# A change to a kernel

A Trainium2 kernel in raw Bass. Each change is traced through the code before it is run; then its result is given, and at the end why.

## The inputs

From the reference program:

~~~python
D_MODEL = 1024
BATCH = 1
SEQ = 512
DEPTH = 2
A_HEADS = 4
A_DK = 128
A_DV = 128
A_KD = A_HEADS * A_DK
A_WIDTH = A_HEADS * A_DV
A_CHUNK = 64
B_Q_HEADS = 8
B_KV_HEADS = 2
B_HEAD_DIM = 64
B_WIDTH = B_Q_HEADS * B_HEAD_DIM
B_KV_WIDTH = B_KV_HEADS * B_HEAD_DIM
WINDOW = 128
ROPE_DIM = B_HEAD_DIM // 4
ROPE_THETA = 500000.0
AB_IN_WIDTH = 2 * A_KD + 2 * A_WIDTH + B_WIDTH + 2 * B_KV_WIDTH
AB_OUT_WIDTH = A_WIDTH + B_WIDTH
POOL_WINDOWS = (2, 4, 8, 16)
POOL_GROUPS = 4
POOL_GROUP = D_MODEL // POOL_GROUPS
D_FF = 2816
CONV_WIDTH = 3
N_EVEN = (DEPTH + 1) // 2
N_ODD = DEPTH // 2
ALPHA = (2.0 * DEPTH) ** 0.25
BETA = (8.0 * DEPTH) ** -0.25
LN_EPS = 1e-5
RMS_EPS = 1e-6
F32 = jnp.float32
GRID_W = 64
CTX_LEN = 256
N_EVEN_2 = (DEPTH + 1) // 2
N_ODD_2 = DEPTH // 2
EPS = 1e-6
RWKV_HEAD = 64
RWKV_HEADS = (3 * D_MODEL // 4) // RWKV_HEAD
RWKV_W = RWKV_HEADS * RWKV_HEAD
LORA_W = 64
LORA_A = 64
FOUR_GROUPS = 4
FOUR_W = D_MODEL - RWKV_W
MIX_W = RWKV_W + FOUR_W
def setup_inputs(seed=0):
    out = dict(first_inputs(seed))
    for name, value in second_inputs(seed + 1).items():
        if name != "x":
            out[name + "_2"] = value
    return out
def setup_inputs(seed=0):
    import zlib
    import numpy as np
    out = dict(_drawn_inputs(seed))
    spreads = {}
    factors = {'hgrn_norm_g': 8.0,
     'attn_sinks': 8.0,
     'pool_scale': 8.0,
     'ffn_conv_b': 7.052,
     'ev_w2_2': 5.269,
     'ev_lnx_b_2': 4.407}
    for name, (base, spread) in spreads.items():
        noise = np.random.default_rng([zlib.crc32(name.encode()), seed]).standard_normal(out[name].shape)
        drawn = base * np.exp(spread * noise) if base else spread * noise
        out[name] = __import__('jax').numpy.asarray(drawn.astype(out[name].dtype))
    for name, factor in factors.items():
        out[name] = (out[name] * factor).astype(out[name].dtype)
    return out
~~~

## The kernel

This version passes the check below. Parts that the changes do not touch are left out, as marked.

~~~python
from contextlib import ExitStack
import math
import numpy as np
import concourse.bass as bass
from concourse import mybir
F32 = mybir.dt.float32
I32 = mybir.dt.int32
ALU = mybir.AluOpType
ACT = mybir.ActivationFunctionType
AX = mybir.AxisListType
P = 128
D = 1024
DT = D // P
T = 512
TC = 256
TA = T + TC
# ... lines 17 to 22 left out
AH = 4
BH, BD = 8, 64
RT = 6
# ... lines 26 to 30 left out
CH = 128
LEVELS = 7
# ... lines 33 to 37 left out
    ("norm_pre", 16), ("norm_post", 16),
    ("mu", 20), ("rw", 9 * RT),
    ("decay", 16),
]
CONSTS = [("ident", P), ("ones", P), ("eps", 5)]
FIRST_CONSTS = [
# ... lines 44 to 50 stand in the diff
    ("ax_cos", T), ("ax_sin", T), ("swap64", P), ("incl_up", P), ("strict_low", P),
]
DFT = [("c512", 4 * T), ("s512", 4 * T), ("c256", 2 * TC), ("s256", 2 * TC), ("f64", 2 * P)]
def offsets(items):
    at, out = 0, {}
# ... lines 56 to 65 left out
def constants():
    p = np.arange(P)
    t = {}
    t["ident"] = np.eye(P)
# ... lines 70 to 72 left out
    for m in range(P):
        if m % 64 < 8:
            perm[m + 8, m] = 1
        elif m % 64 < 16:
# ... lines 77 to 82 left out
    t["type4"] = (p[:, None] % 4 == np.arange(4)[None])
    t["type2"] = (p[:, None] % 2 == np.arange(2)[None])
# ... lines 85 to 87 left out
        same = p[:, None] // n == p[None] // n
        low[:, m] = same & (p[:, None] % n >= n // 2) & (p[None] % n < n // 2)
    t["up"] = low.transpose(2, 1, 0).reshape(P, -1)
    k = np.arange(256)
    rel = p[:, None] + 128 - k[None]
    t["band"] = np.where((rel >= 0) & (rel < 128), 0.0, -1e30)
    w = np.array(POOL_WINDOWS)[:, None]
    t["pool_fix"] = np.broadcast_to((w / np.minimum(np.arange(16)[None] + 1, w)).reshape(1, -1), (P, 64))
# ... lines 96 to 102 stand in the diff
    c0, c1, cr = (np.concatenate([np.asarray(t[n], np.float32) for n, _ in group], 1) for group in (CONSTS, FIRST_CONSTS, RW_CONSTS))
    q = {"swap64": t["swap64"], "incl_up": p[:, None] <= p[None], "strict_low": p[:, None] > p[None]}
    q["dist_f"] = np.maximum(p[None] - p[:, None], 0)
    q["dist_b"] = np.maximum(p[:, None] - p[None], 0)
    q["pos1"] = np.broadcast_to(p[None] + 1, (P, P))
    q["pos1r"] = np.broadcast_to(P - p[None], (P, P))
# ... lines 109 to 113 left out
    q["ax_cos"] = np.concatenate([np.cos(ang), np.cos(ang)])
    q["ax_sin"] = np.concatenate([-np.sin(ang), np.sin(ang)])
    c2 = np.concatenate([np.asarray(q[n], np.float32) for n, _ in CONSTS2], 1)
# ... lines 117 to 127 left out
PE, DVE, ACTE, POOL = "pe_done", "dve_done", "act_done", "pool_done"
# ... lines 129 to 140 left out
        self.ps = ctx.enter_context(nc.psum_tensor("ps", [P, 8, 512], F32))
# ... lines 142 to 144 left out
    def says(self, key, *event):
        self.count[key] += 1
        self.mark(key, *event)
        return self.sems[key], 1
# ... lines 149 to 152 left out
    def mark(self, key, *event):
        if event:
            assert event not in self.events, event
            self.events[event] = (key, self.count[key])
    def when(self, *event):
        key, value = self.known.get(event, (PE, 1))
        assert value > 0, event
        return self.sems[key], value
    def now(self, key):
        return self.sems[key], self.count[key]
    def at(self, name, shape, place=None):
# ... lines 164 to 177 left out
        at, size = P_AT[name]
        return self.par[:, at + a:at + a + (size - a if n is None else n)]
    def c(self, name, a=0, n=None):
        at, size = C_AT[name]
        return self.cst[:, at + a:at + a + (size - a if n is None else n)]
    def f(self, name, a=0, n=None):
        at, size = C1_AT[name]
        return self.cst1[:, at + a:at + a + (size - a if n is None else n)]
    def r(self, name, a=0, n=None):
        at, size = R_AT[name]
        return self.rwc[:, at + a:at + a + (size - a if n is None else n)]
# ... lines 189 to 196 left out
def flat_ps(k, bank, n):
    return flat(k.ps[:, bank:bank + 2, :])[:, 0:n]
# ... lines 199 to 363 left out
def rows_dve(k, st, name, gate, sq, between, bank=lambda n: n % 4):
    v, R, XA = k.nc.vector, k.R, k.XA
    for n in range(DT):
# ... lines 367 to 370 left out
        if n == 3:
            v.wait_ge(*k.now(DVE))
            v.tensor_tensor(sq[:, 0:2, :], R[:, 0:2, :], R[:, 2:4, :], ALU.add).then_inc(*k.says(DVE, st, "half"))
        if n == 4:
            v.wait_ge(*k.when(st, "half sum"))
# ... lines 376 to 382 left out
        if n == 6:
# ... lines 384 to 386 left out
            v.tensor_tensor(sq[:, 0:2, :], sq[:, 0:2, :], sq[:, 4:6, :], ALU.add).then_inc(*k.says(DVE, st, "squares added"))
# ... lines 388 to 399 left out
def rows_hook(k, st, name, sq, kt):
    pe, ones = k.nc.tensor, k.c("ones")
    def hook(n, b, kk):
        if n == 5 and kk == 0:
            pe.wait_ge(*k.when(st, "half"))
            for j in range(2):
                mm = pe.matmul(k.ps[:, C_BANK, :], ones, sq[:, j, :], start=(j == 0), stop=(j == 1))
            mm.then_inc(*k.says(PE, st, "half sum"))
        if n == DT - 1 and kk == 3 * kt // 4:
# ... lines 409 to 412 left out
            pe.wait_ge(*k.when(st, "squares added"))
# ... lines 414 to 480 left out
    bank, s = PRODUCT_AT[j]
    return k.ps[:, 4 * (n % 2) + bank, s * HALF:(s + 1) * HALF]
def left_sums_dve(k, l, n):
    v, A, S = k.nc.vector, left_blocks(k, l, n), k.LS[n % 2]
# ... lines 485 to 489 left out
    v.tensor_tensor(S[:, 2, :, :], A[0, 0], A[1, 0], ALU.subtract).then_inc(*k.says(DVE))
    settled(k, v.tensor_tensor(S[:, 0, :, :], A[1, 0], A[1, 1], ALU.add))
    settled(k, v.tensor_tensor(S[:, 1, :, :], S[:, 0, :, :], A[0, 0], ALU.subtract))
    v.tensor_tensor(S[:, 3, :, :], A[0, 1], S[:, 1, :, :], ALU.subtract).then_inc(*k.says(DVE, "left sums", l, n))
# ... lines 494 to 502 left out
def ffn_pe(k, l):
# ... lines 504 to 506 left out
    for n in range(FT):
        g = k.slab(f"w_up{l}", n)
        A, S, R = left_blocks(k, l, n), k.LS[n % 2], k.RS4
# ... lines 510 to 556 left out
def ffn_act(k, l):
# ... lines 558 to 561 left out
    for n in range(FT):
# ... lines 563 to 565 left out
        a.copy(k.P1[:, n % 2, :], product(k, n, 1)).then_inc(*k.says(ACTE, "first product", l, n))
# ... lines 567 to 607 left out
    sums = rows_hook(k, st, name, k.down_sq, FT)
# ... lines 609 to 637 left out
NCH = T // CH
# ... lines 639 to 647 left out
        mm = pe.matmul(k.ps[:, bank, :], wv[:, kk, (i % 2) * P:(i % 2 + 1) * P], k.H[:, kk, 0:T], start=(kk == 0), stop=(kk == DT - 1))
# ... lines 649 to 651 left out
def ab_tile_act(k, tile, bank):
    a = k.nc.scalar
    a.wait_ge(*k.when("ab mm", tile))
    a.copy(k.Z[:, Z_OF[tile], :], k.ps[:, bank, :]).then_inc(*k.says(ACTE, "ab kept", tile))
def window_values_pe(k, bank):
# ... lines 657 to 661 left out
    mm.then_inc(*k.says(PE, "window values mm"))
    k.mark(PE, "slab used", g)
def window_values_act(k, bank):
    a = k.nc.scalar
    a.wait_ge(*k.when("window values mm"))
    a.copy(k.VB[:].rearrange("p t n -> p (t n)"), k.ps[:, bank, :]).then_inc(*k.says(ACTE, "window values"))
# ... lines 668 to 674 left out
        mm = pe.matmul(k.ps[:, 4 + t, 0:256], k.H[:, kk, t * P:(t + 1) * P], wv[:, kk, :], start=(kk == 0), stop=(kk == DT - 1))
# ... lines 676 to 691 left out
    raw, lb, one = k.p("lb_raw"), k.lbs[:, 0, :], k.lbs[:, 1, :]
# ... lines 693 to 753 left out
def level_gaps_dve(k, m):
    v, E = k.nc.vector, k.E[m % 2]
    half = 1 << m
# ... lines 757 to 769 left out
def level_kept_dve(k, m):
    v = k.nc.vector
    v.wait_ge(*k.when("level mm", m))
    scores = k.ps[:, 0:AH, :].rearrange("p h (c t) -> p (h c) t", t=CH)
    out = k.ATT[:].rearrange("p h (c t) -> p (h c) t", t=CH)
    mask = (k.f("up", m * P, P) if m < LEVELS else k.c("ident")).unsqueeze(1).broadcast_to([P, AH * NCH, CH])
# ... lines 776 to 826 left out
        rows, bank = slice(64 * r, 64 * r + 64), 4 + 2 * r
# ... lines 828 to 831 left out
def block_turn_pe(k, b):
    pe, e0 = k.nc.tensor, key_start(b) // P
    S = k.SM[b % 2]
# ... lines 835 to 840 left out
        bank = 4 + 2 * r
# ... lines 842 to 849 left out
        rows, bank = slice(64 * r, 64 * r + 64), 4 + 2 * r
# ... lines 851 to 856 left out
def block_maximum_dve(k, b):
    v, ks = k.nc.vector, key_start(b)
    w = 256 - ks
    S = k.SM[b % 2]
# ... lines 861 to 879 left out
    S, st = k.SM[b % 2], k.stats[:, b % 2, :, :]
# ... lines 881 to 893 left out
        v.tensor_scalar(k.DG[:, g, :], k.c("ident"), den[:, g:g + 1], None, ALU.mult).then_inc(*k.says(DVE))
# ... lines 895 to 898 left out
        bank = 4 + 2 * r
# ... lines 900 to 906 left out
        rows, bank = slice(64 * r, 64 * r + 64), 4 + 2 * r
        a.wait_ge(*k.when("attention mm", b, r))
        at = T + (b % 2) * P
# ... lines 910 to 979 left out
        mm = pe.matmul(o, k.VA[:, c, h * P:(h + 1) * P], k.ATT[:, h, c * CH:(c + 1) * CH], start=True, stop=(c == 0))
# ... lines 981 to 985 left out
    at = slice(c * CH, (c + 1) * CH)
# ... lines 987 to 1017 left out
        v.tensor_tensor(k.H[:, h, 0:T], k.E[1][:, h, :], k.B[:, h, :], ALU.mult).then_inc(*k.says(DVE, "mixed", h))
def mixer1_pe(k):
    pe = k.nc.tensor
    for j, bank in enumerate((0, 1, 4, 5)):
# ... lines 1022 to 1166 left out
def ab_out_pe(k):
    pe, st = k.nc.tensor, ("norm", 0, 0)
    sums = rows_hook(k, st, "ab_out", k.sq, DT)
# ... lines 1170 to 1182 left out
    for s in range(2):
        for kk in range(4):
            if s == 0:
                pe.wait_ge(*k.when("mixed", kk))
# ... lines 1187 to 1278 left out
    mm = pe.matmul(k.ps[:, MEAN_BANK, :], ones, k.R[:, r, :], start=(n == 0), stop=(n == DT - 1))
# ... lines 1280 to 1282 left out
    mm = pe.matmul(k.ps[:, SQUARE_BANK, :], ones, k.pool_sq[:, r, :], start=(n == 0), stop=(n == DT - 1))
# ... lines 1284 to 1365 left out
    mm = pe.matmul(k.ps[:, PRE_BANK, :], k.c("ones"), (k.sq, k.sq2)[layer][:, kk, :], start=(kk == 0), stop=(kk == DT - 1))
# ... lines 1367 to 1404 left out
def out_rstd_act(k, st, parts, bank=OUT_BANK):
# ... lines 1406 to 1427 left out
        mm = k.nc.tensor.matmul(k.ps[:, 2 * (n % 2) + b, 0:tn], wv[:, kk, (n % 2) * P:(n % 2 + 1) * P], k.O[:, kk, t0:t0 + tn],
                                start=(start and kk == depth[0]), stop=(stop and kk == depth[-1]))
    return mm
def last_head_pe(k):
# ... lines 1432 to 1436 left out
    pe.wait_ge(*k.when("out added", p))
# ... lines 1438 to 1443 left out
def even_out_pe(k):
    pe, st, ones = k.nc.tensor, EVEN_POST, k.c("ones")
    pe.wait_ge(*k.when("head done", RT - 1))
    for n in range(DT):
# ... lines 1448 to 1450 left out
        for b in range(2):
            if n < 2:
                mm = even_out_part_pe(k, n, b, (RT - 1,), False, True)
            elif n == DT - 1 and b == 1:
                even_out_part_pe(k, n, b, range(5), True, False)
                pe.wait_ge(*k.when(st, "squares added", 5))
# ... lines 1457 to 1547 left out
CK = 64
NK = TA // CK
NU = 2 * NK
SLOTS = 32
# ... lines 1552 to 1562 left out
def half(h):
    return slice(64 * h, 64 * h + 64)
# ... lines 1565 to 1570 left out
def mix_dve(k, out, pc, pl, s, *event):
# ... lines 1572 to 1582 left out
    more(ol[:, :-GRID_W], pl[:, GRID_W:], 4).then_inc(*k.says(DVE, "mixed", *event))
# ... lines 1584 to 1597 left out
        mm = k.nc.tensor.matmul(k.ps[:, bank + n, 0:tn], lhsT, rhs[:, t0:t0 + tn], start=True, stop=True)
# ... lines 1599 to 1648 left out
def walk_ready_dve(k):
# ... lines 1650 to 1652 left out
    for b in range(2):
        v.tensor_copy(k.TT[:, :, 32 * b:32 * b + 1], k.r("ident64")[:, 32 * b:32 * b + 1].unsqueeze(1).broadcast_to([P, NU, 1])).then_inc(*k.says(DVE))
    v.memset(k.ZH[:], 0.0).then_inc(*k.says(DVE, "rwkv ready"))
def even_in_act(k):
    a = k.nc.scalar
    for j in range(2):
        a.wait_ge(*k.when("tile", f"FOUR{j}"))
        a.copy(k.FOUR[:, j, 0:TC], k.ps[:, 4 + 2 * j, 0:TC]).then_inc(*k.says(ACTE))
        a.copy(k.FOUR[:, j, TC:TA], k.ps[:, 5 + 2 * j, :]).then_inc(*k.says(ACTE, "four", j))
    a.wait_ge(*k.when("mixed", "WL"))
# ... lines 1663 to 1674 left out
    at, n = F_AT[name]
# ... lines 1676 to 1706 left out
def channel_dft_act(k):
    a = k.nc.scalar
    for t in range(TA // P):
        a.wait_ge(*k.when("channel dft", t))
        a.copy(k.PQ[:, t, :, :], k.ps[:, t % 2, :].rearrange("p (a n) -> p a n", a=2)).then_inc(*k.says(ACTE, "channel dft kept", t))
def time_dft_act(k):
    act = k.nc.scalar
    for a in range(2):
        for b, (c, s, t0, tn, u0) in enumerate(FPARTS):
            act.wait_ge(*k.when("time dft", a, b))
            act.copy(k.O[:, RT + a, t0:t0 + tn], k.ps[:, b, 0:tn]).then_inc(*k.says(ACTE, "fourier", a, b))
def lora_bank(q, what, d):
    if q == 0:
        return {"decay": (0, 6), "rate": (2, 0)}[what][d]
    return {"decay": (2, 4), "rate": (6, 0)}[what][d]
def lora_free_pe(k, q, what, d):
    pe = k.nc.tensor
    if q == 0:
# ... lines 1725 to 1731 stand in the diff
        pe.wait_ge(*k.when("bonus", q - 1))
    elif q > 1:
        pe.wait_ge(*k.when("head centred", q - 2))
def lora_pe(k, q):
    k.nc.tensor.wait_ge(*k.when("w2a2", q))
    for j, (what, src) in enumerate((("decay", k.WL), ("rate", k.AL))):
        for d in range(2):
            lora_free_pe(k, q, what, d)
            wide_mm(k, lora_bank(q, what, d), k.ws[half(d), j, :], src[half(d), :], what + " mm", q, d)
def lora_act(k, q):
    a = k.nc.scalar
    for what, to_of, name, w in (("decay", k.LW, "decay sigmoid", 0), ("rate", k.A, "rate", 2)):
        for d in range(2):
            a.wait_ge(*k.when(what + " mm", q, d))
            if q:
                a.wait_ge(*k.when("end of operands", q - 1))
                a.wait_ge(*k.when("by token mm", q - 1, 5))
            for to, at in TOKENS[d]:
                ins = a.activation(to_of[:, d, to], flat_ps(k, lora_bank(q, what, d), TA)[:, at], ACT.Sigmoid, bias=rw(k, q, w + d))
# ... lines 1751 to 1777 left out
    key_squares_pe(k, q)
    pe.wait_ge(*k.when("rate", q, 0))
    tile_pe(k, f"v{q}", 6)
def last_tiles_pe(k):
    pe = k.nc.tensor
# ... lines 1783 to 1789 stand in the diff
    F, LW, AR, G = k.F[:, d, :], k.LW[:, d, :], k.AR[q % 2][:, d, :, :, :], k.GS[:, d, :]
    v.wait_ge(*k.when("decay sigmoid", q, d))
    if q:
        v.wait_ge(*k.when("by token mm", q - 1, 5))
    settled(k, v.tensor_tensor_scan(F, k.r("scan64"), LW, 0.0, ALU.mult, ALU.add))
    mid, end = by_chunk(F)[:, :, 31:32], by_chunk(F)[:, :, CK - 1:CK]
    v.tensor_tensor(G.unsqueeze(2), end, mid, ALU.subtract).then_inc(*k.says(DVE))
    settled(k, v.tensor_tensor(AR[:, :, 1, :], by_chunk(F), mid.broadcast_to([P, NK, CK]), ALU.subtract))
    v.tensor_tensor(G[:, 0:NK - 1].unsqueeze(2), G[:, 0:NK - 1].unsqueeze(2), mid[:, 1:NK, :], ALU.add).then_inc(*k.says(DVE))
    v.tensor_tensor(AR[:, :, 0, :], AR[:, :, 1, :], by_chunk(LW), ALU.subtract).then_inc(*k.says(DVE, "decay sums", q, d))
def decays_act(k, q, d):
    a, AR = k.nc.scalar, k.AR[q % 2][:, d, :, :, :]
    a.wait_ge(*k.when("decay sums", q, d))
    a.activation(k.EC[:, q % 2, d, :], k.GS[:, d, :], ACT.Exp, scale=-DECAY).then_inc(*k.says(ACTE))
    a.activation(by_chunk(k.LW[:, d, :]), AR[:, :, 1, :], ACT.Exp, scale=DECAY).then_inc(*k.says(ACTE))
    a.activation(AR[:, :, 0, :], AR[:, :, 0, :], ACT.Exp, scale=-DECAY).then_inc(*k.says(ACTE))
    settled_act(k, a.activation(AR[:, :, 1, :], AR[:, :, 1, :], ACT.Exp, scale=-DECAY), "decays", q, d)
def mix_keys_dve(k, q):
# ... lines 1808 to 1811 left out
    v.tensor_scalar(k.KK[:], k.SRC[1], rw(k, q, 4), None, ALU.mult).then_inc(*k.says(DVE, "keys scaled", q))
# ... lines 1813 to 1818 left out
def key_squares_pe(k, q):
    pe = k.nc.tensor
    pe.wait_ge(*k.when("key square", q))
    pe.wait_ge(*k.when("mixed", "k", q))
    wide_mm(k, 2, k.r("blk64"), k.KS, "key squares mm", q)
def key_square_act(k, q):
    a = k.nc.scalar
    a.wait_ge(*k.when("keys scaled", q))
# ... lines 1827 to 1829 left out
def key_floor_act(k, q):
    a = k.nc.scalar
    a.wait_ge(*k.when("key squares mm", q))
    a.activation(k.KS[:], flat_ps(k, 2, TA), ACT.Relu, bias=k.c("eps", 3, 1)).then_inc(*k.says(ACTE, "key squares", q))
# ... lines 1834 to 1838 left out
def both_norms_act(k, q):
# ... lines 1840 to 1842 left out
    a.activation(k.SQ[:], flat_ps(k, 0, TA), ACT.Ln, bias=k.c("eps", 2, 1), scale=1.0 / 64).then_inc(*k.says(ACTE, "head variance read", p))
# ... lines 1844 to 1847 left out
def operands_dve(k, q):
    v = k.nc.vector
    KK, KS, r, k0 = k.KK, k.KS, k.SRC[0], k.SRC[1]
    for d in range(2):
        F, A = k.F[:, d, :], k.A[:, d, :]
        v.wait_ge(*k.when("rate", q, d))
        v.wait_ge(*k.when("decays", q, d))
        settled(k, v.tensor_scalar(F, A, rw(k, q, 5), k.KA1[:, q:q + 1], ALU.mult, ALU.add))
        for to, at in TOKENS[d]:
            v.tensor_tensor(F[:, to], F[:, to], k0[:, at], ALU.mult).then_inc(*k.says(DVE))
    v.wait_ge(*k.when("key norm", q))
    settled(k, v.tensor_tensor(KK[:], KK[:], KS[:], ALU.mult))
    for to, at in TOKENS[1]:
        v.tensor_tensor(KS[:, at], k.F[:, 0, at], k.F[:, 1, to], ALU.add).then_inc(*k.says(DVE))
    v.wait_ge(*k.now(DVE))
    for d in range(2):
        F, A, LW, AR = k.F[:, d, :], k.A[:, d, :], k.LW[:, d, :], k.AR[q % 2][:, d, :, :, :]
        for to, at in TOKENS[d]:
            v.scalar_tensor_tensor(A[:, to], A[:, to], -1.0, KK[:, at], ALU.mult, ALU.mult).then_inc(*k.says(DVE))
        v.tensor_tensor(F, F, LW, ALU.mult).then_inc(*k.says(DVE))
        v.wait_ge(*k.now(DVE))
        v.tensor_tensor(A, A, LW, ALU.mult).then_inc(*k.says(DVE))
        for to, at in TOKENS[d]:
            cs = slice(to.start // CK, to.stop // CK)
            v.tensor_tensor(AR[:, cs, 0, :], AR[:, cs, 0, :], by_chunk(KK[:, at]), ALU.mult).then_inc(*k.says(DVE))
            v.tensor_tensor(AR[:, cs, 1, :], AR[:, cs, 1, :], by_chunk(r[:, at]), ALU.mult).then_inc(*k.says(DVE))
        k.mark(DVE, "operands", q, d)
# ... lines 1875 to 1962 stand in the diff
            q = quarter(h, b)
            a.copy(lanes[q, u0:u1, :], k.SC[q, u0:u1, 0, 32 * b + 1:32 * b + 32]).then_inc(*k.says(ACTE, "gathered", p, n, h, b))
    k.mark(ACTE, "gathered", p, n)
def inverse_turn_dve(k, p):
    v = k.nc.vector
# ... lines 1968 to 1970 left out
def inverse_head_dve(k, p):
# ... lines 1972 to 1974 left out
    for i in range(1, 16):
        tmp = k.tmp[:, 0:2 * i * i].rearrange("p (b c j) -> p b c j", b=2, c=i)
        row = N2[:, :, 32 * i:33 * i].unsqueeze(2).broadcast_to([P, 2, i, i])
        settled(k, v.tensor_tensor(tmp, row, square[:, :, 0:i, 0:i], ALU.mult))
        settled(k, v.tensor_reduce(square[:, :, 0:i, i], tmp, AX.X, ALU.add))
def inverse_tail_dve(k, p):
# ... lines 1981 to 1984 left out
        row = k.XN[:, 32 * i:33 * i].unsqueeze(1).broadcast_to([P, 16, i])
        settled(k, v.tensor_tensor(tmp, row, below[:, 0:16, 0:i], ALU.mult))
        settled(k, v.tensor_reduce(below[:, 0:16, i], tmp, AX.X, ALU.add))
    v.transpose(k.GT[:].rearrange("p (i s) -> p i s", s=SLOTS), k.XT[:, 0:1024].rearrange("p (c i) -> p i c", i=32)[:, 1:32, :])\
        .then_inc(*k.says(DVE, "inverse turned", p))
    for h in range(2):
        q = quarter(h, 0)
        v.transpose(k.TC[q, :], k.XT[q, 0:1024]).then_inc(*k.says(DVE, "inverse back", p, h))
def spread_act(k, p):
# ... lines 1994 to 1996 left out
    a.wait_ge(*k.when("inverse turned", p))
    lanes = k.GT[:].rearrange("p (t s) -> p s t", s=SLOTS)
    for h in range(2):
        for b in range(2):
            q = quarter(h, b)
            a.copy(k.TT[q, :, 32 * b + 1:32 * b + 32], lanes[q, 0:NU, :]).then_inc(*k.says(ACTE, "spread", p, h, b))
    k.mark(ACTE, "spread", p)
def combine_pe(k, p):
    pe = k.nc.tensor
    back = k.TC[:].rearrange("p (c s) -> p c s", s=SLOTS)
    pe.wait_ge(*k.when("inverse back", p, 1))
    pe.wait_ge(*(k.when("head variance read", p - 1) if p else k.when("four gate", 1)))
    for u in range(NU):
        for h in range(2):
            mm = pe.matmul(k.ps[half(h), u // 16, (u % 16) * 32:(u % 16 + 1) * 32], k.SC[half(h), u, 0, :], back[half(h), :, u], start=True, stop=True)
        if u == 15:
            mm.then_inc(*k.says(PE, "half product", p, 0))
    mm.then_inc(*k.says(PE, "half product", p, 1))
    pe.wait_ge(*k.when("spread", p))
    pe.wait_ge(*(k.when("key squares", p + 1) if p + 1 < RT else k.when("head gate", p)))
    for u in range(NU):
        if u % 15 == 0:
            pe.wait_ge(*k.when("half product kept", p, u // 15))
        for h in range(2):
            mm = pe.matmul(k.ps[half(h), 2 + u // 16, (u % 16) * 32:(u % 16 + 1) * 32],
                           k.ZH[half(h), 32 * u:32 * u + 64], k.TT[half(h), u, 32:64], start=True, stop=True)
# ... lines 2023 to 2025 left out
def combine_act(k, p):
    a = k.nc.scalar
    for n, (u0, un) in enumerate(((0, 16), (16, 8))):
        a.wait_ge(*k.when("half product", p, n))
        for h in range(2):
            q = quarter(h, 1)
            ins = a.copy(k.ZH[q, 32 * u0:32 * (u0 + un)], k.ps[q, n, 0:32 * un])
            ins.then_inc(*k.says(ACTE, "half product kept", p, n, h))
        k.mark(ACTE, "half product kept", p, n)
    for n, (u0, un) in enumerate(((0, 16), (16, 8))):
        a.wait_ge(*k.when("corner", p, n))
        for h in range(2):
            q = quarter(h, 0)
            ins = a.copy(k.TT[q, u0:u0 + un, 32:64], k.ps[q, 2 + n, 0:32 * un].rearrange("p (u t) -> p u t", t=32))
            ins.then_inc(*k.says(ACTE, "corner kept", p, n, h))
        k.mark(ACTE, "corner kept", p, n)
# ... lines 2042 to 2109 stand in the diff
def walk_act(k, p):
    a = k.nc.scalar
    for c in range(NK):
        for d in range(2):
            a.wait_ge(*k.when("rhs", p, d, c))
            a.copy(k.PB[:, d, :], k.ps[:, chain_bank(d, c, "rhs"), 0:CK]).then_inc(*k.says(ACTE, "rhs kept", p, d, c))
        for d in range(2):
            a.wait_ge(*k.when("solved", p, d, c))
            a.copy(k.SC[:, NK * d + c, 0, :], k.ps[:, chain_bank(d, c, "solved"), 2 * CK:3 * CK]).then_inc(*k.says(ACTE, "solved kept", p, d, c))
        for d in range(2):
            if c + 1 < NK:
                a.wait_ge(*k.when("state mm", p, d, c + 1))
                a.mul(k.SC[:, NK * d + c, 2, :], k.ps[:, chain_bank(d, c, "state"), CK:2 * CK], k.EC[:, p % 2, d, c:c + 1])\
                    .then_inc(*k.says(ACTE, "state", p, d, c + 1))
def out_added_dve(k, p):
    v, O = k.nc.vector, k.O[:, p, :]
    v.wait_ge(*k.when("chunk out", p, 0, NK - 1))
    settled(k, v.tensor_tensor(O, O, flat_ps(k, 4, TA), ALU.add))
    v.wait_ge(*k.when("chunk out", p, 1, NK - 1))
    for to, at in TOKENS[1]:
        ins = v.tensor_tensor(O[:, at], O[:, at], flat_ps(k, 6, TA)[:, to], ALU.add)
        ins.then_inc(*k.says(DVE, "out added", p, to.start))
    k.mark(DVE, "out added", p)
def head_mean_pe(k, p):
# ... lines 2134 to 2140 stand in the diff
    v.wait_ge(*k.when("head mean", p))
    v.scalar_tensor_tensor(O, flat_ps(k, 4 if p == RT - 1 else 0, TA), -1.0 / 64, O, ALU.mult, ALU.add).then_inc(*k.says(DVE, "head centred", p))
def head_square_act(k, p):
    a = k.nc.scalar
    a.wait_ge(*k.when("head centred", p))
    a.wait_ge(*(k.when("head done", p - 1) if p else k.when("fourier gated", 1)))
    a.activation(k.SQ[:], k.O[:, p, :], ACT.Square).then_inc(*k.says(ACTE, "head squares", p))
def head_gate_act(k, p):
    a, bank, to = k.nc.scalar, 2 if p == RT - 1 else 0, gate_home(k, p)
# ... lines 2150 to 2152 left out
    else:
        a.wait_ge(*k.when("end of operands", p))
# ... lines 2155 to 2311 left out
def axial_dve(k, what, X, t0, j):
# ... lines 2313 to 2318 left out
    v.tensor_tensor(x, x, rot, ALU.add).then_inc(*k.says(DVE, *what, "turned", j))
# ... lines 2320 to 2388 left out
        mm = pe.matmul(k.ps[:, 3 + 4 * (u % 2), 0:256], k.H[:, kk, t * P:(t + 1) * P], wv[:, kk, :], start=(kk == 0), stop=(kk == DT - 1))
# ... lines 2390 to 2392 left out
def value_unit_act(k, u):
    a, s, t = k.nc.scalar, u // NC, u % NC
    a.wait_ge(*k.when("value unit", u))
    a.copy(k.V[:, t, s * 256:(s + 1) * 256], k.ps[:, 3 + 4 * (u % 2), 0:256]).then_inc(*k.says(ACTE, "value kept", u))
def c2(k, name, a=0, n=None):
    at, size = C2_AT[name]
# ... lines 2399 to 2433 left out
        b.bank = 4 * n
# ... lines 2435 to 2444 left out
def retention_scores_pe(k, h):
# ... lines 2446 to 2449 left out
    pe.wait_ge(*k.when("od", "k", "turned", RH - 1))
    for c in range(NC):
        mm = pe.transpose(k.ps[:, b.bank + c // 4, (c % 4) * P:(c % 4 + 1) * P], k.Kr[:, h, c * P:(c + 1) * P], k.c("ident"))
    mm.then_inc(*k.says(PE, "keys turned", h))
    for c in range(NL):
        mm = pe.matmul(k.ps[:, b.bank + 2, c * P:(c + 1) * P], k.Kr[:, h, TC + c * P:TC + (c + 1) * P], k.Q[:, h, c * P:(c + 1) * P], start=True, stop=True)
    mm.then_inc(*k.says(PE, "retention scores", h))
def retention_scores_dve(k, h):
    v, b = k.nc.vector, k.heads[h % 2]
    ps = flat_ps(k, b.bank, TA).rearrange("p (c t) -> p c t", t=P)
    if h == 1:
        v.wait_ge(*k.when("latents out", 1))
    v.wait_ge(*k.when("keys turned", h))
# ... lines 2463 to 2468 left out
    v.wait_ge(*k.when("retention scores", h))
    v.tensor_tensor(b.ATT[:], k.ps[:, b.bank + 2, :].rearrange("p (c t) -> p c t", c=NL), k.DD[:, h, :].unsqueeze(1).broadcast_to([P, NL, P]), ALU.mult).then_inc(*k.says(DVE))
    for d in range(2):
        v.tensor_tensor(b.QX[:, d, :].rearrange("p (c t) -> p c t", t=CH), k.Q[:, h, :].rearrange("p (c t) -> p c t", t=CH),
                        k.XI[:, d, h, :].unsqueeze(1).broadcast_to([P, NL, P]), ALU.mult).then_inc(*k.says(DVE))
def retention_states_pe(k, h):
    pe, b = k.nc.tensor, k.heads[h % 2]
    pe.wait_ge(*k.when("keys decayed", h))
# ... lines 2477 to 2500 left out
        mm = pe.matmul(o, b.R[:, 1, NL - 1 - c, :], b.QX[:, 1, a], start=False, stop=True)
# ... lines 2502 to 2578 left out
def odd_out_pe(k):
# ... lines 2580 to 2594 left out
    for n in range(3, DT):
# ... lines 2596 to 2599 left out
        for kk in range(DT):
            if n == DT - 1 and kk == 5:
                pe.wait_ge(*k.when(st, "squares added", 5))
# ... lines 2603 to 2610 left out
def lay_memory(k):
# ... lines 2612 to 2622 left out
    k.VT = k.at("V64", [P, 2, NK, CK], ring + NSLOT * SLOT2)
# ... lines 2624 to 2643 left out
    k.S = k.at("S", [P, NCH - 1, AH, P])
# ... lines 2645 to 2665 left out
    k.AR = [k.at("AR0", [P, 2, NK, 2, CK]), k.at("AR1", [P, 2, NK, 2, CK], xa)]
# ... lines 2667 to 2677 left out
    k.LW, k.A = k.at("LW", [P, 2, TA]), k.at("A", [P, 2, TA])
    k.F, k.KK, k.KS = k.at("F", [P, 2, TA]), k.at("KK", [P, TA]), k.at("KS", [P, TA])
    keys, lanes = k.at("keys", [P, TA]), k.top
    rv = k.at("queries_values", [P, 2, TA])
    k.SRC = [rv[:, 0, :], keys[:], rv[:, 1, :]]
# ... lines 2683 to 2685 left out
    k.SC = k.at("SC", [P, NU, 4, CK])
    k.TOK = k.at("TOK", [P, NU, 2, CK])
# ... lines 2688 to 2696 left out
    k.Kr, values = k.at("Kr", [P, RH, TA]), k.top
# ... lines 2698 to 2830 left out
def slabs(w, cols, tiles=2):
# ... lines 2832 to 2905 left out
~~~

## The check

Each version is built for the chip and then run in the instruction-level simulator with its race detector on. The run must end, and the outputs must be finite and agree with the reference within bounds. A version can fail by a data race, a semaphore race, a deadlock, NaN or inf, wrong values, a read of memory that it has not written, or a refusal by the build. The simulator fills memory that was never written with NaN and refuses most reads of bytes that still belong to an earlier tile.

## Change 1, to the kernel above

~~~diff
--- before.py
+++ after.py
@@ -44,7 +44,7 @@
     ("rope_perm", P), ("inv_freq", 1), ("rope_sign", 1), ("up", LEVELS * P), ("band", 256), ("pool_fix", 4 * 16), ("scan_reset", T),
 ]
 RW_CONSTS = [
-    ("blk64", P), ("type4", 4), ("type2", 2), ("scan64", TA), ("mask256", 256), ("ident64", 64), ("flip64", 64),
+    ("blk64", P), ("type4", 4), ("type2", 2), ("scan64", TA), ("mask128", 128), ("ident64", 64), ("flip64", 64),
 ]
 CONSTS2 = [
     ("dist_f", P), ("dist_b", P), ("pos1", P), ("pos1r", P), ("zpos", 2),
@@ -96,7 +96,7 @@
     t["scan_reset"] = np.broadcast_to((np.arange(T) % CH != 0)[None], (P, T))
     t["scan64"] = np.broadcast_to((np.arange(TA) % 64 != 0)[None], (P, TA))
     s, t64 = p[:, None] % 64, np.arange(64)[None]
-    t["mask256"] = np.concatenate([s < t64, s <= t64, s < t64, s <= t64], 1)
+    t["mask128"] = np.concatenate([s < t64, s <= t64], 1)
     t["ident64"] = s == t64
     t["flip64"] = s == 63 - t64
     t["eps"] = np.broadcast_to(np.array([[LN_EPS, EPS, GN_EPS, -1e-24, 1e-24]]), (P, 5))
@@ -1725,7 +1725,7 @@
         pe.wait_ge(*{("decay", 0): k.when("tanh"), ("decay", 1): k.when("four", 1),
                      ("rate", 0): k.when("mixed", "AL"), ("rate", 1): k.when("decay sigmoid", 0, 0)}[what, d])
     elif (what, d) == ("decay", 0):
-        pe.wait_ge(*k.when("masked", q - 1, 1, 5))
+        pe.wait_ge(*k.when("masked", q - 1, 1, 2))
     elif (what, d) == ("decay", 1):
         pe.wait_ge(*k.when("by token", q - 1, 5))
     elif (what, d) == ("rate", 0):
@@ -1783,7 +1783,7 @@
     pe.wait_ge(*k.when("head centred", RT - 2))
     tile_pe(k, f"g{RT - 2}", 0)
     head_variance_pe(k, RT - 2)
-    pe.wait_ge(*k.when("masked", RT - 1, 1, 5))
+    pe.wait_ge(*k.when("masked", RT - 1, 1, 2))
     tile_pe(k, f"g{RT - 1}", 2)
 def decay_sums_dve(k, q, d):
     v = k.nc.vector
@@ -1875,88 +1875,118 @@
     k.mark(DVE, "end of operands", q)
 def bonus_products_dve(k, q):
     k.nc.vector.scalar_tensor_tensor(k.KS[:], k.SRC[0], rw(k, q, 6), k.KS[:], ALU.mult, ALU.mult).then_inc(*k.says(DVE, "bonus products", q))
+def scores_group_pe(k, q, d, i):
+    pe, n = k.nc.tensor, 3 * d + i
+    if n >= 2:
+        pe.wait_ge(*k.when("masked", q, (n - 2) // 3, (n - 2) % 3))
+    for j in range(4):
+        c = 4 * i + j
+        at = slice(c * CK, (c + 1) * CK)
+        for bank, keys, side in ((2 * (n % 2), k.A, 0), (2 * (n % 2) + 1, k.F, 1)):
+            for h in range(2):
+                rhs = k.AR[q % 2][half(h), d, c, :, :].rearrange("p a t -> p (a t)")
+                mm = pe.matmul(k.ps[half(h ^ side), bank, j * 128:(j + 1) * 128], keys[half(h), d, at], rhs, start=True, stop=True)
+    mm.then_inc(*k.says(PE, "scores", q, d, i))
+def token_pe(k, u, a):
+    pe, ident = k.nc.tensor, k.r("ident64")
+    d, c = divmod(u, NK)
+    at = slice(c * CK, (c + 1) * CK)
+    for h in range(2):
+        if a:
+            mm = pe.matmul(k.ps[half(h), 5, (u % 8) * CK:(u % 8 + 1) * CK], k.A[half(h), d, at], ident[half(h), :], start=True, stop=True)
+        else:
+            mm = pe.matmul(k.ps[half(1 - h), 4, (u % 8) * CK:(u % 8 + 1) * CK], k.F[half(h), d, at], ident[half(h), :], start=True, stop=True)
+    return mm
+def value_turned_pe(k, c):
+    for h in range(2):
+        mm = k.nc.tensor.matmul(k.ps[half(1 - h), 6 + c // 8, (c % 8) * CK:(c % 8 + 1) * CK], k.SRC[2][half(h), c * CK:(c + 1) * CK],
+                                k.r("ident64")[half(h), :], start=True, stop=True)
+    return mm
+def value_flipped_pe(k, c):
+    other = 3 - c if c < 4 else 15 - c
+    for h in range(2):
+        mm = k.nc.tensor.matmul(k.ps[half(h), 6 + c // 8, (c % 8) * CK:(c % 8 + 1) * CK], k.r("flip64")[half(h), :], k.VT[half(h), 0, other, :],
+                                start=True, stop=True)
+    return mm
 def scores_pe(k, q):
-    pe, ident = k.nc.tensor, k.r("ident64")
-    val = k.SRC[2]
+    pe = k.nc.tensor
     if q == 0:
         pe.wait_ge(*k.when("fourier", 1, 1))
         pe.wait_ge(*k.when("key squares", 0))
-    for d in range(2):
-        pe.wait_ge(*k.when("operands", q, d))
-        for i in range(NK // 2):
-            n = 6 * d + i
-            if n >= 4:
-                pe.wait_ge(*k.when("masked", q, (n - 4) // 6, (n - 4) % 6))
-            for j in range(2):
-                c = 2 * i + j
-                at = slice(c * CK, (c + 1) * CK)
-                for h in range(2):
-                    rhs = k.AR[q % 2][half(h), d, c, :, :].rearrange("p a t -> p (a t)")
-                    pe.matmul(k.ps[half(h), n % 4, j * 256:j * 256 + 128], k.A[half(h), d, at], rhs, start=True, stop=True)
-                for h in range(2):
-                    rhs = k.AR[q % 2][half(h), d, c, :, :].rearrange("p a t -> p (a t)")
-                    mm = pe.matmul(k.ps[half(h), n % 4, j * 256 + 128:j * 256 + 256], k.F[half(h), d, at], rhs, start=True, stop=True)
-            mm.then_inc(*k.says(PE, "scores", q, d, i))
-        if d == 1:
+    pe.wait_ge(*k.when("operands", q, 0))
+    scores_group_pe(k, q, 0, 0)
+    scores_group_pe(k, q, 0, 1)
+    pe.wait_ge(*(k.when("out added", q - 1) if q else k.when("mixed", "v", q)))
+    for c in range(NK):
+        turned = value_turned_pe(k, c)
+        if c < 8:
+            mm = token_pe(k, c, 1)
+        if c == 7:
+            mm.then_inc(*k.says(PE, "by token mm", q, 0))
+    turned.then_inc(*k.says(PE, "values turned", q))
+    scores_group_pe(k, q, 0, 2)
+    pe.wait_ge(*k.when("values", q))
+    for c in range(NK):
+        flipped = value_flipped_pe(k, c)
+        if c < 8:
+            mm = token_pe(k, c, 0)
+        if c == 7:
+            mm.then_inc(*k.says(PE, "by token mm", q, 1))
+    flipped.then_inc(*k.says(PE, "values flipped", q))
+    pe.wait_ge(*k.when("operands", q, 1))
+    scores_group_pe(k, q, 1, 0)
+    scores_group_pe(k, q, 1, 1)
+    for g in range(1, 3):
+        pe.wait_ge(*k.when("by token", q, 2 * g - 1))
+        for u in range(8 * g, 8 * g + 8):
+            kept = token_pe(k, u, 1)
+            mm = token_pe(k, u, 0)
+        kept.then_inc(*k.says(PE, "by token mm", q, 2 * g))
+        mm.then_inc(*k.says(PE, "by token mm", q, 2 * g + 1))
+        if g == 1:
+            scores_group_pe(k, q, 1, 2)
             pe.wait_ge(*k.when("values back", q))
             pe.wait_ge(*k.when("bonus products", q))
             wide_mm(k, 6, k.r("blk64"), k.KS, "bonus mm", q)
-        if d == 0:
-            pe.wait_ge(*(k.when("out added", q - 1) if q else k.when("mixed", "v", q)))
-            for c in range(NK):
-                for h in range(2):
-                    mm = pe.matmul(k.ps[half(h), 6 + c // 8, (c % 8) * CK:(c % 8 + 1) * CK], val[half(h), c * CK:(c + 1) * CK], ident[half(h), :], start=True, stop=True)
-            mm.then_inc(*k.says(PE, "values turned", q))
-        for g in range(3 * d, 3 * d + 3):
-            if g >= 2:
-                pe.wait_ge(*k.when("by token", q, g - 2))
-            for j in range(4):
-                c = (4 * g + j) % NK
-                at = slice(c * CK, (c + 1) * CK)
-                for h in range(2):
-                    pe.matmul(k.ps[half(h), 4 + g % 2, j * 128:j * 128 + 64], k.F[half(h), d, at], ident[half(h), :], start=True, stop=True)
-                for h in range(2):
-                    mm = pe.matmul(k.ps[half(h), 4 + g % 2, j * 128 + 64:j * 128 + 128], k.A[half(h), d, at], ident[half(h), :], start=True, stop=True)
-            mm.then_inc(*k.says(PE, "by token mm", q, g))
-        if d == 0:
-            pe.wait_ge(*k.when("values", q))
-            for c in range(NK):
-                other = 3 - c if c < 4 else 15 - c
-                for h in range(2):
-                    mm = pe.matmul(k.ps[half(h), 6 + c // 8, (c % 8) * CK:(c % 8 + 1) * CK], k.r("flip64")[half(h), :], k.VT[half(h), 0, other, :], start=True, stop=True)
-            mm.then_inc(*k.says(PE, "values flipped", q))
 def masks_dve(k, q, d):
     v = k.nc.vector
-    mask = k.r("mask256").rearrange("p (a t) -> p a t", a=4).unsqueeze(1).broadcast_to([P, 2, 4, CK])
-    for i in range(NK // 2):
-        n, u = 6 * d + i, NK * d + 2 * i
+    mask = k.r("mask128").rearrange("p (a t) -> p a t", a=2).unsqueeze(1).broadcast_to([P, 4, 2, CK])
+    for i in range(3):
+        n, u = 3 * d + i, NK * d + 4 * i
         v.wait_ge(*k.when("scores", q, d, i))
-        v.tensor_tensor(k.SC[:, u:u + 2, :, :], k.ps[:, n % 4, :].rearrange("p (u a t) -> p u a t", u=2, a=4), mask, ALU.mult)\
+        v.tensor_tensor(k.SC[:, u:u + 4, 0:2, :], k.ps[:, 2 * (n % 2), :].rearrange("p (u a t) -> p u a t", u=4, a=2), mask, ALU.mult)\
+            .then_inc(*k.says(DVE, "masked keys", q, d, i))
+        v.tensor_tensor(k.SC[:, u:u + 4, 2:4, :], k.ps[:, 2 * (n % 2) + 1, :].rearrange("p (u a t) -> p u a t", u=4, a=2), mask, ALU.mult)\
             .then_inc(*k.says(DVE, "masked", q, d, i))
 def bonus_dve(k, q):
     v = k.nc.vector
     v.wait_ge(*k.when("bonus mm", q))
     v.tensor_tensor(k.O[:, q, :], flat_ps(k, 6, TA), k.SRC[2], ALU.mult).then_inc(*k.says(DVE, "bonus", q))
-GATHERS = ((0, 5, 0, 12), (1, 3, 12, 20), (1, 5, 20, 24))
+GATHERS = ((0, 2, 0, 12), (1, 1, 12, 20), (1, 2, 20, 24))
+def token_act(k, q, g):
+    a, u = k.nc.scalar, 8 * (g // 2)
+    a.wait_ge(*k.when("by token mm", q, g))
+    a.copy(k.TOK[:, u:u + 8, 1 - g % 2, :], k.ps[:, 5 - g % 2, :].rearrange("p (u i) -> p u i", u=8)).then_inc(*k.says(ACTE, "by token", q, g))
 def scores_act(k, q):
     a = k.nc.scalar
     a.wait_ge(*k.when("values turned", q))
     a.copy(k.VT[:, 0, :, :].rearrange("p c i -> p (c i)"), flat_ps(k, 6, TA)).then_inc(*k.says(ACTE, "values", q))
-    for g in range(6):
-        a.wait_ge(*k.when("by token mm", q, g))
-        a.copy(k.TOK[:, 4 * g:4 * g + 4, :, :].rearrange("p u a i -> p (u a i)"), k.ps[:, 4 + g % 2, :]).then_inc(*k.says(ACTE, "by token", q, g))
-        if g == 2:
-            a.wait_ge(*k.when("values flipped", q))
-            a.copy(k.VT[:, 1, :, :].rearrange("p c i -> p (c i)"), flat_ps(k, 6, TA)).then_inc(*k.says(ACTE, "values back", q))
-            gather_act(k, q, 0)
-        elif g == 4:
-            gather_act(k, q, 1)
+    token_act(k, q, 0)
+    token_act(k, q, 1)
+    a.wait_ge(*k.when("values flipped", q))
+    a.copy(k.VT[:, 1, :, :].rearrange("p c i -> p (c i)"), flat_ps(k, 6, TA)).then_inc(*k.says(ACTE, "values back", q))
+    gather_act(k, q, 0)
+    token_act(k, q, 2)
+    token_act(k, q, 3)
+    gather_act(k, q, 1)
+    token_act(k, q, 4)
+    token_act(k, q, 5)
     gather_act(k, q, 2)
 def gather_act(k, p, n):
     a, (d, i, u0, u1) = k.nc.scalar, GATHERS[n]
     if p == 0 and n == 0:
         a.wait_ge(*k.when("lanes cleared"))
-    a.wait_ge(*k.when("masked", p, d, i))
+    a.wait_ge(*k.when("masked keys", p, d, i))
     lanes = k.GT[:].rearrange("p (t s) -> p s t", s=SLOTS)
     for h in range(2):
         for b in range(2):
@@ -2042,68 +2072,94 @@
 def chain_bank(d, c, what):
     x = c % 2
     return 2 * d + {"rhs": x, "solved": 1 - x, "state": x}[what]
+def chunk_ps(k, h, d, c):
+    return k.ps[half(h), 4 + 2 * d + c // 8, (c % 8) * CK:(c % 8 + 1) * CK]
+def out_values_pe(k, p, d, c):
+    for h in range(2):
+        mm = k.nc.tensor.matmul(chunk_ps(k, h, d, c), k.VT[half(1 - h), d, c, :], k.SC[half(1 - h), NK * d + c, 3, :], start=True, stop=False)
+    mm.then_inc(*k.says(PE, "out values", p, d, c))
 def out_pe(k, p, d, c):
     pe, u = k.nc.tensor, NK * d + c
-    for h in range(2):
-        o = k.ps[half(h), 4 + 2 * d + c // 8, (c % 8) * CK:(c % 8 + 1) * CK]
-        pe.matmul(o, k.VT[half(h), d, c, :], k.SC[half(h), u, 3, :], start=True, stop=False)
+    pe.wait_ge(*k.when("out values", p, d, c))
     if c:
         for h in range(2):
-            o = k.ps[half(h), 4 + 2 * d + c // 8, (c % 8) * CK:(c % 8 + 1) * CK]
-            pe.matmul(o, k.SC[half(h), u - 1, 2, :], k.AR[p % 2][half(h), d, c, 1, :], start=False, stop=False)
+            pe.matmul(chunk_ps(k, h, d, c), k.SC[half(h), u - 1, 2, :], k.AR[p % 2][half(h), d, c, 1, :], start=False, stop=False)
     for h in range(2):
-        o = k.ps[half(h), 4 + 2 * d + c // 8, (c % 8) * CK:(c % 8 + 1) * CK]
-        mm = pe.matmul(o, k.SC[half(h), u, 0, :], k.SC[half(h), u, 1, :], start=False, stop=True)
+        mm = pe.matmul(chunk_ps(k, h, d, c), k.SC[half(h), u, 0, :], k.SC[half(h), u, 1, :], start=False, stop=True)
     mm.then_inc(*k.says(PE, "chunk out", p, d, c))
-def walk_inputs_pe(k, p, d, c):
-    pe, ident = k.nc.tensor, k.r("ident64")
+def rhs_values_pe(k, p, d, c):
     for h in range(2):
-        pe.matmul(k.ps[half(h), chain_bank(d, c, "state"), CK:2 * CK], k.TOK[half(h), NK * d + c, 0, :], k.VT[half(h), d, c, :], start=True, stop=False)
-    if c:
-        for h in range(2):
-            pe.matmul(k.ps[half(h), chain_bank(d, c, "state"), CK:2 * CK], ident[half(h), :], k.SC[half(h), NK * d + c - 1, 2, :], start=False, stop=False)
+        mm = k.nc.tensor.matmul(k.ps[half(h), chain_bank(d, c, "rhs"), 0:CK], k.SC[half(1 - h), NK * d + c, 2, :], k.VT[half(1 - h), d, c, :],
+                                start=True, stop=(c == 0))
+    mm.then_inc(*k.says(PE, "rhs values", p, d, c))
+    if c == 0:
+        k.mark(PE, "rhs", p, d, 0)
+def state_values_pe(k, p, d, c):
+    for h in range(2):
+        mm = k.nc.tensor.matmul(k.ps[half(h), chain_bank(d, c, "state"), CK:2 * CK], k.TOK[half(1 - h), NK * d + c, 0, :], k.VT[half(1 - h), d, c, :],
+                                start=True, stop=False)
+    mm.then_inc(*k.says(PE, "state values", p, d, c))
+def state_kept_pe(k, p, d, c):
+    k.nc.tensor.wait_ge(*k.when("state values", p, d, c))
+    for h in range(2):
+        k.nc.tensor.matmul(k.ps[half(h), chain_bank(d, c, "state"), CK:2 * CK], k.r("ident64")[half(h), :], k.SC[half(h), NK * d + c - 1, 2, :],
+                           start=False, stop=False)
 def walk_pe(k, p):
     pe = k.nc.tensor
     pe.wait_ge(*k.when("corner kept", p, 1))
     pe.wait_ge(*k.when("values back", p))
     pe.wait_ge(*k.when("by token", p, 5))
     for d in range(2):
-        for h in range(2):
-            mm = pe.matmul(k.ps[half(h), chain_bank(d, 0, "rhs"), 0:CK], k.SC[half(h), NK * d, 2, :], k.VT[half(h), d, 0, :], start=True, stop=True)
-        mm.then_inc(*k.says(PE, "rhs", p, d, 0))
+        rhs_values_pe(k, p, d, 0)
     for c in range(NK):
         if c:
             for d in range(2):
+                pe.wait_ge(*k.when("rhs values", p, d, c))
                 pe.wait_ge(*k.when("state", p, d, c))
                 for h in range(2):
                     mm = pe.matmul(k.ps[half(h), chain_bank(d, c, "rhs"), 0:CK], k.AR[p % 2][half(h), d, c, 0, :], k.SC[half(h), NK * d + c - 1, 2, :],
                                    start=False, stop=True)
                 mm.then_inc(*k.says(PE, "rhs", p, d, c))
-            if c == 1 and p + 1 < RT:
+        if c == 1:
+            if p + 1 < RT:
                 pe.wait_ge(*k.when("mixed", "r", p + 1))
+            out_values_pe(k, p, 0, 0)
+        elif c:
             out_pe(k, p, 0, c - 1)
         for d in range(2):
             pe.wait_ge(*k.when("rhs kept", p, d, c))
             for h in range(2):
                 mm = pe.matmul(k.ps[half(h), chain_bank(d, c, "solved"), 2 * CK:3 * CK], k.TT[half(h), NK * d + c, :], k.PB[half(h), d, :], start=True, stop=True)
             mm.then_inc(*k.says(PE, "solved", p, d, c))
+        if c == 1:
+            out_pe(k, p, 0, 0)
         if c + 1 < NK:
             for d in range(2):
-                walk_inputs_pe(k, p, d, c)
+                state_values_pe(k, p, d, c)
+        if c:
+            out_values_pe(k, p, 0, c)
+        if c == 1:
+            if p + 1 < RT:
+                pe.wait_ge(*k.when("mixed", "v", p + 1))
+            out_values_pe(k, p, 1, 0)
+        if c + 1 < NK:
             for d in range(2):
+                if c:
+                    state_kept_pe(k, p, d, c)
+            for d in range(2):
+                pe.wait_ge(*k.when("state values", p, d, c))
                 pe.wait_ge(*k.when("solved kept", p, d, c))
                 for h in range(2):
                     mm = pe.matmul(k.ps[half(h), chain_bank(d, c, "state"), CK:2 * CK], k.TOK[half(h), NK * d + c, 1, :], k.SC[half(h), NK * d + c, 0, :],
                                    start=False, stop=True)
                 mm.then_inc(*k.says(PE, "state mm", p, d, c + 1))
         if c:
-            if c == 1 and p + 1 < RT:
-                pe.wait_ge(*k.when("mixed", "v", p + 1))
             out_pe(k, p, 1, c - 1)
         if c + 1 < NK:
             for d in range(2):
-                for h in range(2):
-                    pe.matmul(k.ps[half(h), chain_bank(d, c + 1, "rhs"), 0:CK], k.SC[half(h), NK * d + c + 1, 2, :], k.VT[half(h), d, c + 1, :], start=True, stop=False)
+                rhs_values_pe(k, p, d, c + 1)
+        if c:
+            out_values_pe(k, p, 1, c)
     for d in range(2):
         pe.wait_ge(*k.when("solved kept", p, d, NK - 1))
         out_pe(k, p, d, NK - 1)
@@ -2134,7 +2190,7 @@
     pe = k.nc.tensor
     pe.wait_ge(*k.when("out added", p))
     if p + 1 < RT:
-        pe.wait_ge(*k.when("masked", p + 1, 1, 5))
+        pe.wait_ge(*k.when("masked", p + 1, 1, 2))
     wide_mm(k, 0, k.r("blk64"), k.O[:, p, :], "head mean", p)
 def head_centred_dve(k, p):
     v, O = k.nc.vector, k.O[:, p, :]
~~~

### Trace

1. The hunks, in order.
- RW_CONSTS: `mask256` (256 columns) becomes `mask128` (128); constants() builds it to match.
- lora_free_pe, last_tiles_pe, head_mean_pe: "masked" index 5 becomes 2.
- scores_pe: groups of four chunks over bank pairs 0/1 and 2/3; F products, F tokens and turned values land in swapped halves; tokens use bank 5 (A) and 4 (F), eight units a group.
- masks_dve: two multiplies per group, "masked keys" then "masked".
- scores_act, token_act, gather_act: TOK copied per side; GATHERS re-indexed.
- Walk: value matmuls split out (`rhs_values_pe`, `state_values_pe`, `out_values_pe`), reading `half(1 - h)`, each with an event and a wait before the accumulating matmul.

2. Mask: `R_AT` comes from RW_CONSTS and `cr` concatenates by the same list, so widths agree. `mask128` = [s<t, s<=t], viewed `a=2`, broadcast [P,4,2,CK]. The output `SC[:, u:u+4, 0:2, :]` is [P,4,2,64] and the PSUM view "p (u a t)" with u=4, a=2 is 4*2*64 = 512. Shapes agree. One PSUM input, and the mask is in SBUF: legal. Any remaining use of `mask256` would lie in a left-out part; none is printed.

3. Half layout. F score: keys `half(h)`, output `half(h ^ 1)`, so SC slots 2 and 3 of head h sit in half 1-h. F token: TOK slot 0 of head h in half 1-h. Values turned: VT[0] of head h in half 1-h. Flip: `half(h)` to `half(h)` over VT[0], so VT[1] is also swapped. Consumers: out values contract VT[half(1-h)] with SC[half(1-h),...,3] into half(h): head h throughout. Rhs values: SC[half(1-h),...,2] with VT[half(1-h)]: right. State values: TOK[half(1-h),...,0] with VT[half(1-h)]: right. A sides (SC 0 and 1, TOK 1) stay in half(h); gather and combine read SC slot 0 in half(h). Consistent.

Slot 2 is then overwritten: walk_act writes the state into SC[:, NK*d+c, 2, :] from PSUM half(h), unswapped, and the readers `SC[half(h), u - 1, 2, :]` take it unswapped. Slot 0 receives solved, unswapped. The overwrite of slot 2 of unit c comes after "state mm" c+1, while the read of slot 2 by rhs values c was earlier on PE, whose matmuls complete in program order.

4. Row tiles and PSUM. The Trainium skill's PSUM page says two TensorE writes from different row tiles into one bank × quadrant at once raise a collision. Head h reads rows half(h); within an unswapped group the output half is half(h), so row tile 0 writes quadrants 0-1 and row tile 1 writes 2-3. In a swapped group row tile 0 writes quadrants 2-3. The danger is mixing both kinds in one bank close together. Score groups: A keys in bank 2(n%2), F in 2(n%2)+1: each bank has one kind. Tokens: A in bank 5 unswapped, F in bank 4 swapped. Values turned: banks 6, 7 swapped; flipped: unswapped, same banks, but only after "values" is waited for, which follows "values turned". Bonus mm in bank 6 uses full rows after "values back". Score banks are reused only after "masked" of n-2, so those matmuls have finished.

5. Walk mixing. rhs values c write bank chain_bank columns 0:CK, swapped; the accumulating matmul with AR is unswapped into the same bank. Guard: `pe.wait_ge(*k.when("rhs values", p, d, c))`. State: state_values swapped; state_kept waits for "state values"; the TOK matmul also waits. Out: out_pe waits for "out values".

The finer question is other matmuls in the same banks. Bank for d, c: "rhs" x, "solved" 1-x, "state" x. With c=1, d=0: rhs bank 1, solved bank 0, state bank 1. The solved matmul (unswapped) goes into bank 0; then state_values c=1 (swapped) into bank 1. The last unswapped writer in bank 1 was rhs c=1, waited for through "rhs kept". Next, rhs_values c=2 go into bank 0, swapped; the last unswapped writer there is solved c=1, waited for through "solved kept" before "state mm". At c=0: rhs bank 0, state bank 0, solved bank 1; rhs_values c=1 to bank 1 after "solved kept" 0. Conversely, the unswapped solved c=1 into bank 0: previous swapped writer there is state values c=0, waited for. State values in bank 0 at c=0: prior rhs values c=0 is the same kind.

6. Out banks 4 + 2d + c//8, several chunks per bank. out_values c (swapped) follows out_pe c-1 (unswapped) in the same bank. For d=0, c=2: out_pe(0,1), then both "rhs kept" waits, solved matmuls, state values, then out_values(0,2) into bank 4. Is out_pe(0,1) finished? Matmuls start and complete in order, and no later wait need cover it: "rhs kept" c=2 depends on "rhs" c=2, issued before out_pe. So up to six matmuls lie between (two solved, per d two; four state). At c=1: out_pe(0,0), four state matmuls, out_values(0,1), with no wait between. Can row tile 0's swapped write overlap row tile 1's unswapped write? In between sit eight-odd matmuls of 64 columns, with alternating row tiles; row tile 0 matmuls queue behind row tile 0 ones. The skill shows tiles running concurrently and ends in order, but gives no distance that counts as ordered.

7. The d=1 side: out_pe(1, c-1), rhs_values (four matmuls), out_values(1, c) into bank 6: again no wait, distance four. Whether the checker demands semaphores here rests on how it judges PE against PE. The passing structure before the change kept rows equal to output halves, so offers no precedent. The author places waits for adjacent opposite kinds and separates the rest by four matmuls; the four between include both row tiles writing other banks, and each later matmul of the same row tile must stream after the earlier one. A clash needs out_pe's last matmul (h=1, rows 64+, output half 1) beside out_values h=0 (rows 0+, output half 1), with matmuls from rows 64+ between that must start before it, in order. Those cannot start until the rows-64 matmul has streamed. So overlap is bounded away, apart from drain.

8. has_written: `start=True` in out_values clears its bank's bits over the quadrants written. In bank 4, out_values(0, c) runs only after out_pe(0, c-1) stopped, so no group is open. At c=1: out_values(0,0), out_pe(0,0), out_values(0,1): fine. For d=1: out_values(1,0), out_pe(1,0) and out_values(1,1): fine. At c=7 to 8 the bank changes. In the chain bank, state values start=True in bank x while rhs columns 0:CK are complete and kept. rhs_values c+1 start in the bank of solved c, kept. The open rhs c+1 group shares bank 1-x with state c+1, which starts after rhs c+1 closes; and "solved" c+1 starts in the other bank, x, where state c is closed. Was state c read by then? "state", c+1 was waited for before rhs.

rhs_values c+1 into bank 1-x: does ACT still read there? Solved c was kept. Clean. State values c=1 (bank 1): ACT's rhs read done for both d.

9. Collisions with ACT in scores: bank 5 is written with group 0, copied after "by token mm" 0; g=1 waits for "by token" (1), which follows 0 in ACT. g=2 waits for 3. Bank 4 tokens while DVE/ACT use others. For q>0, "out added" q-1 precedes banks 4-7. For q=0, bank 4 onwards had `("decay",1)` use bank 6 and FOUR use; "fourier" 1,1 and operands cover those. Score group 0 and 1 now take banks 0-3 at once, as four groups did before.

10. Deadlock: token 0 needs "values turned" first on ACT; PE issues it before scores group (0,2). "turned" increments before "values" wait. Group (0,2), n=2, waits masked(0,0): DVE does masks after operands 0. PE then waits "operands" 1, after which masks(0) is free either way. Gather 1 waits masked keys(1,1), which needs scores (1,1), issued before "by token" 1. Token 2,3 precede; PE g=1 waits by token 1 only; g=2 waits by token 3, and gather 1 follows token 3. No cycle. "values back" wait in PE after group (1,2) precedes nothing blocking: ACT reaches it after token 1.
Event reuse: "by token mm" q,0 is claimed after its last matmul, in order. `k.when("by token mm", q-1, 5)` covers all PE reads of F and A, since it is the last token increment; A and F scores (1,2) come earlier.

11. GATHERS: (0,2) covers u 0-11, (1,1) u 12-19, (1,2) u 20-23: matches 4 per group. Gather reads slot 0 only, covered by "masked keys". combine_pe reads SC slot 0, through inverse. Walk reads slots 1-3: is "masked"(1,2) waited? The walk waits "corner kept", "values back" and "by token" 5; the later inverse events on DVE come after "masked" 1,2 on the same queue, and "corner" chains through "spread" from "inverse turned", a later DVE count. Closed. combine's banks 0-3 follow "spread" or inverse events likewise.

12. Forecast: the layout, shapes, waits and accumulation bits agree. The riskiest access is out_values against out_pe of the preceding chunk in one bank with swapped row tiles; intervening row-tile matmuls and in-order completion separate them rather than a wait. A pass is forecast, with a PSUM conflict the main alternative.

Verdict before the run: it passes the check (chance of passing: 70 in 100).

### Result

The version failed with a data race.

~~~text
PsumBankConflict: PSUM bank conflict (core 0): PE WRITE(ps) and the earlier PE WRITE(ps) both use PSUM bank 4, partitions 0-31, and nothing orders them: the earlier instruction is PE instruction #2901 and engine PE is only synchronized with PE instructions through #2896. PSUM collision: two Tensor Engine matmuls from different row tiles (stationary operands at SBUF partitions 0 and 64, tiling mode 64x64) write the same PSUM bank quadrant (partitions 0-63 and 0-63) without ordering. The PE array runs different row tiles of one tiling mode concurrently; on trn2 this is NRT error 1004 (PSUM_COLLISION) at 4 or more fp32 columns per matmul and silently wrong sums at 1-2 columns.
Prior Instruction I-3754 :  PE Matmult wait:S[pe_done]>=355 out=[dt.float32@ps_set+2048:[[4096, 64], [1, 64]]] in=[dt.float32@SC_130_set+64:[[6144, 64], [1, 64]], dt.float32@SC_130_set:[[6144, 64], [1, 64]]] start_tensor_calc=False stop_tensor_calc=True tile_size=(64, 64) tile_position=(0, 0) 
Current Instruction I-3760 :  PE Matmult out=[dt.float32@ps_set+2112:[[4096, 64], [1, 64]]] in=[dt.float32@SC_130_set+393664:[[6144, 64], [1, 64]], dt.float32@V64_59_set+98368:[[1536, 64], [1, 64]]] start_tensor_calc=True stop_tensor_calc=False tile_size=(64, 64) tile_position=(64, 0) 
~~~

## Trying a fix

Steps 6 and 7 left this pair without a wait. Prior I-3754, at `ps`+2048 with rows 0, is `out_pe(0,0)`; current I-3760, at +2112 with `V64` rows 64, is `out_values_pe(0,1)`. Both write bank 4's lower half; waiting inside `out_values_pe` covers both directions.

~~~diff
--- before.py
+++ after.py
@@ -2076,4 +2076,6 @@
     return k.ps[half(h), 4 + 2 * d + c // 8, (c % 8) * CK:(c % 8 + 1) * CK]
 def out_values_pe(k, p, d, c):
+    if c % 8:
+        k.nc.tensor.wait_ge(*k.when("chunk out", p, d, c - 1))
     for h in range(2):
         mm = k.nc.tensor.matmul(chunk_ps(k, h, d, c), k.VT[half(1 - h), d, c, :], k.SC[half(1 - h), NK * d + c, 3, :], start=True, stop=False)
~~~

Each value matmul now follows the completed "chunk out" of the preceding chunk in its bank; chunks 0 and 8 open banks whose older writes were already waited for. The awaited event is always issued earlier on the same engine, so no cycle arises. The chain banks have their waits. The remaining risk is a fault that this stop hid, above all in the later passes, where `scores_pe` waits for "out added" sooner than before and the order of the vector work is not printed. Chance of passing: 83 in 100.

The patched version passed the check.

The run confirms that the wait in `out_values_pe` removes the conflict; the patched version was not run on a chip. It cures the fault and keeps the change whole. Given up is any overlap of a chunk's value matmuls with the preceding `out_pe` of the same bank. "Both directions" holds only for both values of `d`: from swapped to unswapped, `out_pe` already waited for "out values". The forecast's statement on older writes rests partly on left-out lines.

## Why change 1 failed

Different row tiles of one tiling mode may run together but must not write one PSUM bank quadrant at once, and software must order them: the message and the Trainium skill's PSUM page say so. Before the change, in the scores and the walk as printed, each `half(h)` operand wrote `half(h)`, so among those matmuls one row tile alone reached a quadrant.

A chip is exposed too: that page measured such writes as an error, and these are wide enough. Whether this pair overlaps in time on a chip was not tested.

The trace in hindsight. Steps 6 and 7 reached the place and dismissed it. Step 6 wrote "with no wait between"; step 7 concluded "So overlap is bounded away, apart from drain." That took intervening matmuls as order, but completion in program order does not keep two row tiles from writing at the same time. Step 12 repeated the error with "intervening row-tile matmuls and in-order completion separate them rather than a wait".

The code's own `pe.wait_ge(*k.when("out values", p, d, c))` guards one direction of the swap; nothing guarded the other until the patched version.

The numbers were wrong too. Five matmuls lie between the reported pair, not "eight-odd". At `c = 2` eight lie between `out_pe(0,1)` and `out_values(0,2)` (four solved, four state), not six. At `c = 11`, `rhs_values_pe` is skipped, so `out_pe(1,10)` and `out_values(1,11)` are adjacent in bank 7, which step 7's "distance four" missed. Step 7 also gave `out_values` `h = 0` the rows and output of `h = 1`: it reads partitions 64 up and writes half 0.

To carry over. When a change makes matmuls from different row tiles of one tiling mode write the same PSUM bank and quadrant, require at each switch of row tile, in both directions, a wait that covers the earlier matmul's completion, directly or through another engine's event, or an explicit drain; matmuls issued in between are neither.
